# A change to a kernel

A Trainium2 kernel in Tile for eight cores. Each change is traced through the code before it is run; then its result is given, and at the end why.

## The inputs

From the reference program:

~~~python
D_MODEL = 1024
BATCH = 1
SEQ = 512
DEPTH = 1
D_MIX = D_MODEL
POOL_WIDTH = D_MIX // 4
POOL_WINDOWS = (2, 4, 8, 16)
POOL_GROUP = POOL_WIDTH // len(POOL_WINDOWS)
ATT_WIDTH = D_MIX - POOL_WIDTH
HEAD_DIM = 64
N_ATT_HEADS = ATT_WIDTH // HEAD_DIM
DILATED_GROUPS = ((128, 1), (512, 4), (2048, 16))
ATT_BLOCK = 128
N_BUCKETS = 32
MAX_DISTANCE = 2048
N_EXPERTS = 32
TOP_K = 4
D_FF = D_MODEL
SWIGLU_LIMIT = 7.0
SWIGLU_ALPHA = 1.702
MOE_BLOCK = 128
RMS_EPS = 1e-5
NEG_INF = -1e30
kernel_name = 'hybrid_pool_dilated_attn_moe'
_drawn_inputs = setup_float32
def setup_float32(seed: int = 0) -> dict:
    key = jax.random.key(0)
    ks = jax.random.split(key, 16)
    f32 = jnp.float32
    n_in = POOL_WIDTH + 3 * ATT_WIDTH
    nrm = lambda k, shape, scale: jax.random.normal(k, shape, f32) * scale
    return {
        'x': jax.random.normal(ks[0], (BATCH, SEQ, D_MODEL), f32),
        'norm1_g': 1.0 + nrm(ks[1], (DEPTH, D_MODEL), 0.05),
        'w_in': nrm(ks[2], (DEPTH, D_MODEL, n_in), D_MODEL ** -0.5),
        'pool_w': nrm(ks[3], (DEPTH, len(POOL_WINDOWS), POOL_GROUP, POOL_GROUP), POOL_GROUP ** -0.5),
        'pool_scale': 1.0 + nrm(ks[4], (DEPTH, POOL_WIDTH), 0.1),
        'rel_bias': nrm(ks[5], (N_BUCKETS, N_ATT_HEADS), 0.5),
        'w_out': nrm(ks[6], (DEPTH, D_MIX, D_MODEL), D_MIX ** -0.5),
        'norm2_g': 1.0 + nrm(ks[7], (DEPTH, D_MODEL), 0.05),
        'router_w': nrm(ks[8], (DEPTH, D_MODEL, N_EXPERTS), D_MODEL ** -0.5),
        'router_b': nrm(ks[9], (DEPTH, N_EXPERTS), 0.01),
        'w_gate_up': nrm(ks[10], (DEPTH, N_EXPERTS, D_MODEL, 2 * D_FF), D_MODEL ** -0.5),
        'b_gate_up': nrm(ks[11], (DEPTH, N_EXPERTS, 2 * D_FF), 0.02),
        'w_down': nrm(ks[12], (DEPTH, N_EXPERTS, D_FF, D_MODEL), D_FF ** -0.5),
        'b_down': nrm(ks[13], (DEPTH, N_EXPERTS, D_MODEL), 0.02),
        'final_g': 1.0 + nrm(ks[14], (D_MODEL,), 0.05),
    }
def setup_float32(seed=0):
    import zlib
    import numpy as np
    out = dict(_drawn_inputs(seed))
    spreads = {}
    factors = {'b_gate_up': 5.538, 'b_down': 6.299}
    for name, (base, spread) in spreads.items():
        noise = np.random.default_rng([zlib.crc32(name.encode()), seed]).standard_normal(out[name].shape)
        drawn = base * np.exp(spread * noise) if base else spread * noise
        out[name] = __import__('jax').numpy.asarray(drawn.astype(out[name].dtype))
    for name, factor in factors.items():
        out[name] = (out[name] * factor).astype(out[name].dtype)
    return out
def setup_inputs():
    return {k: jnp.asarray(v).astype(jnp.bfloat16) for k, v in setup_float32(0).items()}
~~~

## The kernel

This version passes the check below. Lines that stand in the diff are not repeated here, as marked.

~~~python
# ... lines 1 to 4 stand in the diff
import concourse.tile as tile
from concourse import mybir
BF = mybir.dt.bfloat16
F32 = mybir.dt.float32
HF = mybir.dt.float16
ALU = mybir.AluOpType
ACT = mybir.ActivationFunctionType
AX = mybir.AxisListType
G8 = [list(range(8))]
CORES = ("core_a", "core_b", "hbm")
# ... lines 15 to 20 stand in the diff
        "w_gate_up": (None, CORES, None, None),
        "b_gate_up": (None, CORES, None),
        "w_down": (None, CORES, None, None),
    }
def _bf(a):
    return np.asarray(a, np.float32).astype(ml_dtypes.bfloat16)
def _bias_rows():
    m = np.zeros((34, 640), np.float32)
    for j in range(639):
        delta = 511 - j
        if delta < 0:
            m[32, j] = NEG
            continue
        bucket = max(b for b, s in enumerate(BUCKET_STARTS) if s <= delta)
        m[bucket, j] = 1.0
        mult = (delta <= 128) + (delta % 4 == 0) + (delta % 16 == 0)
        if mult == 0:
            m[32, j] = NEG
        else:
            hi = float(_bf(math.log(mult)))
            m[32, j] = hi
            m[33, j] = math.log(mult) - hi
    return _bf(m)
def _pool_bands():
    out = np.zeros((8, 128, 3, 128), np.float32)
    for c in range(8):
        w = (2, 4, 8, 16)[c // 2]
        for s in range(128):
            for t in range(128):
                if 0 <= t - s < w:
                    out[c, s, 0, t] = 1.0 / min(t + 1, w)
                    out[c, s, 1, t] = 1.0 / w
                if t == s:
                    out[c, s, 0, t] -= 1.0
                    out[c, s, 1, t] -= 1.0
                if t + 128 - s < w:
                    out[c, s, 2, t] = 1.0 / w
    return _bf(out)
def _const_bf():
    eye = np.eye(128, dtype=np.float32)
    tri = np.zeros((128, 128), np.float32)
    one = np.zeros((128, 128), np.float32)
    for k in range(64):
        one[k, :] = 1.0
        for m in range(128):
# ... lines 66 to 193 stand in the diff
            DVE.memset(lw[:], 1.0)
            DVE.tensor_copy(lw[0:32, :], relc[:, h:h + 1].to_broadcast([32, 128]))
            wide = T([128, 640], HF, f"wide{h}")
            for c0, n in ((0, 512), (512, 128)):
# ... lines 198 to 238 stand in the diff
            ps = PS()
# ... lines 240 to 271 stand in the diff
            if i:
# ... lines 273 to 319 stand in the diff
            h, c = kk // 4, kk % 4
            for dup in range(2):
                PE.matmul(plg[64 * dup:64 * dup + 64, 0:32], x2t[:, c * 128 + 64 * h:c * 128 + 64 * h + 64], rwg[:, kk, :], start=kk == 0, stop=kk == 7)
        lg = T([128, 32], F32, "lg")
        DVE.scalar_tensor_tensor(lg[:], plg[:, 0:32], rstd2[:], rb[:], op0=ALU.mult, op1=ALU.add)
        v8 = T([128, 8], F32, "v8")
        DVE.max(v8[:], lg[:])
        nv = T([128, 1], F32, "nv")
        DVE.tensor_scalar(nv[:], v8[:, 0:1], -1.0, None, op0=ALU.mult)
        ex = T([128, 32], F32, "ex")
        SC.activation(ex[:], lg[:], ACT.Exp, bias=nv[:])
        em = T([128, 32], F32, "em")
        es_ = T([128, 1], F32, "es_")
        DVE.scalar_tensor_tensor(em[:], lg[:], v8[:, 3:4], ex[:], op0=ALU.is_ge, op1=ALU.mult, accum_out=es_[:])
        er = T([128, 1], F32, "er")
        DVE.reciprocal(er[:], es_[:])
# ... lines 336 to 354 stand in the diff
        PE.matmul(ppos[:, 0:32], tri[0:64, :], msk[0:64].rearrange("p r e -> p (r e)"), start=True, stop=False)
        for r in range(7):
# ... lines 357 to 363 stand in the diff
        XT = T([128, 8, 4 * CAP], BF, "XT", tag="s1")
        pg = [PS() for _ in range(8)]
        for r in range(8):
            for c in range(4):
# ... lines 368 to 395 stand in the diff
            a = T([128, 8, CAP], BF, f"act{e}")
            DVE.scalar_tensor_tensor(a[:], us[:], 1.0, sg[:], op0=ALU.add, op1=ALU.mult)
            act.append(a)
            if e == 0:
                for ee in range(4):
                    pt = PS(BF)
                    for r in range(8):
                        PE.transpose(pt[0:CAP, r * 64:(r + 1) * 64], P[0:64, r, ee, :], ident[0:64, 0:64])
                    (DVE.tensor_copy if ee % 2 else SC.copy)(gat[0:CAP, ee, :], pt[0:CAP, 0:512])
                psl = PS()
                for ee in range(4):
# ... lines 407 to 452 stand in the diff
                in_=fin[64 * h:64 * h + 64, :, :])
~~~

## The check

Each version is built for the chip and then run in the instruction-level simulator with its race detector on. The run must end, and the outputs must be finite and agree with the reference within bounds. A version can fail by a data race, a semaphore race, a deadlock, NaN or inf, wrong values, a read of memory that it has not written, or a refusal by the build. The simulator fills memory that was never written with NaN and refuses most reads of bytes that still belong to an earlier tile. Tile gives a tile its slot at its first write; tiles of one tag take their slots in the order in which the code first writes them, while other ready work may be reordered; a deadlock over slots is found when the kernel is built.

## Change 1, to the kernel above

~~~diff
--- before.py
+++ after.py
@@ -1,4 +1,5 @@
 import math
+from contextlib import ExitStack
 import ml_dtypes
 import numpy as np
 import concourse.bass as bass
@@ -15,6 +16,8 @@
 CAP = 96
 EPS = 1e-5
 NEG = -30000.0
+WBUFS = 13
+DEPTH = 4
 BUCKET_STARTS = [*range(16), 16, 22, 30, 40, 54, 73, 99, 134, 182, 246, 332, 450]
 def input_shard_spec():
     return {
@@ -66,128 +69,134 @@
             tri[k, m] = 1.0 if k < m % 64 else 0.0
     iota = np.broadcast_to(np.arange(1, CAP + 1, dtype=np.float32)[None], (128, CAP))
     return _bf(np.concatenate([eye, tri, one, iota], axis=1))
-def _const_f32():
-    eye = np.eye(128, dtype=np.float32)
-    p = np.arange(128)
-    pair = (p[:, None] % 64 == p[None] % 64).astype(np.float32) / 1024.0
-    return np.concatenate([eye, pair], axis=1)
 def kernel(tc, ins, outs):
-    nc = tc.nc
-    out = outs[0]
-    PE = nc.tensor
-    DVE = nc.vector
-    SC = nc.scalar
-    POOL = nc.gpsimd
-    SP = nc.sync
-    cbf_d = nc.inline_tensor(_const_bf(), name="cbf")
-    cf_d = nc.inline_tensor(_const_f32(), name="cf32")
-    oh_d = nc.inline_tensor(_bias_rows(), name="onehot")
-    band_d = nc.inline_tensor(_pool_bands(), name="bands")
-    pid = SP.partition_id()
-    grp = SP.snap(pid // 2)
-    odd = SP.snap(pid % 2)
-    hA = SP.snap(grp * 3 + odd * 2)
-    hB = SP.snap(grp * 3 + 1)
-    from contextlib import ExitStack
     with ExitStack() as es:
-        pool = es.enter_context(tc.sbuf_pool(name="main", bufs=1))
-        wp = es.enter_context(tc.sbuf_pool(name="wts", bufs=1))
-        psp = es.enter_context(tc.psum_pool(name="ps", bufs=8))
-        drp = es.enter_context(tc.tile_pool(name="dr", bufs=1, space=bass.MemoryType.DRAM))
-        def T(shape, dt, name, **kw):
-            return pool.tile(shape, dt, name=name, **kw)
-        def PS(dt=F32):
-            return psp.tile([128, 512 if dt == F32 else 1024], dt, tag="ps", name="ps")
+        _Kernel(tc, ins, outs, es).run()
+class _Kernel:
+    def __init__(self, tc, ins, outs, es):
+        self.tc, self.nc, self.ins, self.out = tc, tc.nc, ins, outs[0]
+        self.pool = es.enter_context(tc.sbuf_pool(name="main", bufs=1))
+        self.wp = es.enter_context(tc.sbuf_pool(name="wts", bufs=1))
+        self.psp = es.enter_context(tc.psum_pool(name="ps", bufs=8))
+        self.drp = es.enter_context(tc.tile_pool(name="dr", bufs=1, space=bass.MemoryType.DRAM))
+    def T(self, shape, dt, name, **kw):
+        return self.pool.tile(shape, dt, name=name, **kw)
+    def PS(self, dt=F32):
+        return self.psp.tile([128, 512 if dt == F32 else 1024], dt, tag="ps", name="ps")
+    def run(self):
+        with self.tc.manual_schedule(engines={mybir.EngineType.PE, mybir.EngineType.SP}):
+            self.body()
+    def exchange(self, dst, src, **pattern):
+        tc = self.tc
+        with tc.collective(replica_groups=G8, shared_outs=[dst], sems=1) as cc:
+            (s0,) = cc.sems
+            inc = cc.remote_dma_broadcast_einops(dst, src, remote_sem=s0, **pattern)
+            cc.wait_inc(s0, inc, acquire=[dst])
+    def weights(self, upto):
+        nc, tc, ins = self.nc, self.tc, self.ins
+        while self.wslot < min(upto, 24):
+            i = self.wslot
+            self.wslot += 1
+            if i < 16:
+                e, k2 = divmod(i, 4)
+                t = self.wp.tile([128, 2, 2, 1024], BF, tag="w", bufs=WBUFS, name="gu")
+                for kk in range(2):
+                    k = 2 * k2 + kk
+                    self.gu[e, k] = t[:, kk].rearrange("p a b -> p (a b)")
+                    for half in range(2):
+                        self.wdma(t[:, kk, half, :], ins["w_gate_up"][0, e, k * 128:(k + 1) * 128, half * 1024:(half + 1) * 1024])
+            else:
+                q, e2 = divmod(i - 16, 2)
+                t = self.wp.tile([128, 2, 8, 256], BF, tag="w", bufs=WBUFS, name="wd")
+                for ee in range(2):
+                    e = 2 * e2 + ee
+                    self.wd[q, e] = t[:, ee]
+                    src = ins["w_down"][0, e].rearrange("(f p) c -> p f c", p=128)
+                    for fh in range(2):
+                        self.wdma(t[:, ee, 4 * fh:4 * fh + 4, :], src[:, 4 * fh:4 * fh + 4, q * 256:(q + 1) * 256])
+    def wdma(self, dst, src):
+        d = self.nc.sync.dma_start(out=dst, in_=src)
+        if len(self.wq) >= DEPTH:
+            self.tc.add_manual_dep(d.ins, self.wq[-DEPTH].name, mybir.DependencyInfo(mybir.DependencyClass.Sync, mybir.DependencyReason.DATA), reason="pace")
+        self.wq.append(d.ins)
+    def body(self):
+        tc, nc, ins, out = self.tc, self.nc, self.ins, self.out
+        T, PS = self.T, self.PS
+        PE, DVE, SC, POOL, SP = nc.tensor, nc.vector, nc.scalar, nc.gpsimd, nc.sync
+        self.wslot, self.gu, self.wd, self.wq = 0, {}, {}, []
+        SLOW = dict(allow_slow_non_contiguous=True)
+        cbf_d = nc.inline_tensor(_const_bf(), name="cbf")
+        oh_d = nc.inline_tensor(_bias_rows(), name="onehot")
+        band_d = nc.inline_tensor(_pool_bands(), name="bands")
+        def ids(eng):
+            pid = eng.partition_id()
+            grp = eng.snap(pid // 2)
+            odd = eng.snap(pid % 2)
+            return pid, grp, odd, eng.snap(grp * 3 + odd * 2), eng.snap(grp * 3 + 1)
+        wz = T([128, 512], BF, "wz")
+        DVE.memset(wz[:], 0.0)
+        mhalf = T([128, 1], F32, "mhalf")
+        POOL.memset(mhalf[:], -0.5)
+        cbf = T([128, 128 * 3 + CAP], BF, "cbf_s")
+        SC.dma_start(out=cbf[:], in_=cbf_d[:, :])
+        rowsb = T([80, 128], BF, "rowsb")
+        SC.dma_start(out=rowsb[0:8, :], in_=ins["norm1_g"][0].rearrange("(k p) -> k p", p=128))
         xall = T([128, 4, 1024], BF, "xall", tag="s2")
-        xt = [xall[:, i, :] for i in range(4)]
         for i in range(4):
-            SP.dma_start(out=xt[i], in_=ins["x"][0, i * 128:(i + 1) * 128, :])
-        cbf = T([128, 128 * 3 + CAP], BF, "cbf_s")
-        SP.dma_start(out=cbf[:], in_=cbf_d[:, :])
-        cf = T([128, 256], F32, "cf_s")
+            SP.dma_start(out=xall[:, i, :], in_=ins["x"][0, i * 128:(i + 1) * 128, :])
         ident, tri, ones, iota = cbf[:, 0:128], cbf[:, 128:256], cbf[:, 256:384], cbf[:, 384:384 + CAP]
+        wraw = T([128, 8, 416], BF, "wraw", tag="s4")
+        win = ins["w_in"][0].rearrange("(k p) c -> p k c", p=128)
+        pid, grp, odd, hA, hB = ids(SP)
+        for o, src, n in ((0, hA * 64 + 256, 64), (64, hB * 64 + 256, 64), (128, hA * 64 + 1024, 64), (192, hB * 64 + 1024, 64),
+                          (256, hA * 64 + 1792, 64), (320, hB * 64 + odd * 32 + 1792, 32), (352, grp * 64, 64)):
+            SP.dma_start(out=wraw[:, :, o:o + n], in_=win[:, :, bass.ds(src, n)])
+        ppid, pgrp, podd, pA, pB = ids(POOL)
+        relc = T([32, 2], BF, "relc")
+        POOL.dma_start(out=relc[:, 0:1], in_=ins["rel_bias"][:, bass.ds(pA, 1)], **SLOW)
+        POOL.dma_start(out=relc[:, 1:2], in_=ins["rel_bias"][:, bass.ds(pB, 1)], **SLOW)
+        oh = T([34, 640], BF, "oh")
+        POOL.dma_start(out=oh[:], in_=oh_d[:, :])
         identh = T([128, 128], HF, "identh")
         DVE.tensor_copy(identh[:], ident)
-        identf, pair = cf[:, 0:128], cf[:, 128:256]
-        g1 = T([128, 8], BF, "g1")
-        SP.dma_start(out=g1[:], in_=ins["norm1_g"][0].rearrange("(k p) -> p k", p=128), allow_slow_non_contiguous=True)
-        wqk = T([128, 8, 256], BF, "wqk")
-        wvu = T([128, 8, 160], BF, "wvu")
-        wqkh = T([128, 8, 256], HF, "wqkh")
-        wvuh = T([128, 8, 160], HF, "wvuh")
-        win = ins["w_in"][0].rearrange("(k p) c -> p k c", p=128)
-        SP.dma_start(out=wqk[:, :, 0:64], in_=win[:, :, bass.ds(hA * 64 + 256, 64)])
-        SP.dma_start(out=wqk[:, :, 64:128], in_=win[:, :, bass.ds(hB * 64 + 256, 64)])
-        SP.dma_start(out=wqk[:, :, 128:192], in_=win[:, :, bass.ds(hA * 64 + 1024, 64)])
-        SP.dma_start(out=wqk[:, :, 192:256], in_=win[:, :, bass.ds(hB * 64 + 1024, 64)])
-        SP.dma_start(out=wvu[:, :, 0:64], in_=win[:, :, bass.ds(hA * 64 + 1792, 64)])
-        SP.dma_start(out=wvu[:, :, 64:96], in_=win[:, :, bass.ds(hB * 64 + odd * 32 + 1792, 32)])
-        SP.dma_start(out=wvu[:, :, 96:160], in_=win[:, :, bass.ds(grp * 64, 64)])
-        oh = T([34, 640], BF, "oh")
-        SP.dma_start(out=oh[:], in_=oh_d[:, :])
-        relc = T([32, 2], BF, "relc")
-        SP.dma_start(out=relc[:, 0:1], in_=ins["rel_bias"][:, bass.ds(hA, 1)], allow_slow_non_contiguous=True)
-        SP.dma_start(out=relc[:, 1:2], in_=ins["rel_bias"][:, bass.ds(hB, 1)], allow_slow_non_contiguous=True)
+        pwarm = PS()
+        for _ in range(11):
+            PE.matmul(pwarm[:], wz[:, 0:128], wz[:], start=True, stop=True)
+        g1c = T([128, 8], F32, "g1c")
+        prow = PS(BF)
+        PE.transpose(prow[:, 0:8], rowsb[0:8, :], ident[0:8, 0:8])
+        DVE.tensor_copy(g1c[:], prow[:, 0:8])
+        hT = T([128, 8, 512], HF, "hT", tag="s1")
+        for i in range(4):
+            junk = T([128, 1024], BF, "junk", bufs=1)
+            ss = T([128, 1], F32, "ss", bufs=4)
+            SC.activation(junk[:], xall[:, i, :], ACT.Square, accum_out=ss[:])
+            ms = T([128, 1], F32, "ms", bufs=4)
+            POOL.tensor_scalar(ms[:], ss[:], 1.0 / 1024.0, EPS, op0=ALU.mult, op1=ALU.add)
+            rs = T([128, 1], F32, "rs", bufs=4)
+            POOL.tensor_tensor(rs[:], ms[:], mhalf[:], op=ALU.pow)
+            hn = T([128, 1024], HF, "hn", bufs=2)
+            DVE.tensor_scalar(hn[:], xall[:, i, :], rs[:], None, op0=ALU.mult)
+            ps = PS(HF)
+            for k in range(8):
+                PE.transpose(ps[:, k * 128:(k + 1) * 128], hn[:, k * 128:(k + 1) * 128], identh[:])
+            pv = ps[:].rearrange("p (k t) -> p k t", k=8)
+            DVE.tensor_copy(hT[:, 0:4, i * 128:(i + 1) * 128], pv[:, 0:4, :])
+            SC.copy(hT[:, 4:8, i * 128:(i + 1) * 128], pv[:, 4:8, :])
+        rows2 = T([72, 128], BF, "rows2")
         band = T([128, 3, 128], BF, "band")
-        SP.dma_start(out=band[:], in_=band_d[bass.ds(pid, 1)].rearrange("a p b t -> p (a b) t"))
+        POOL.dma_start(out=band[:], in_=band_d[bass.ds(ppid, 1)].rearrange("a p b t -> p (a b) t"))
         plw = T([64, 32], BF, "plw")
-        SP.dma_start(out=plw[:], in_=ins["pool_w"][0][bass.ds(grp, 1), :, bass.ds(odd * 32, 32)].rearrange("a p d -> p (a d)"), allow_slow_non_contiguous=True)
+        POOL.dma_start(out=plw[:], in_=ins["pool_w"][0][bass.ds(pgrp, 1), :, bass.ds(podd * 32, 32)].rearrange("a p d -> p (a d)"), **SLOW)
         pscb = T([128, 1], BF, "pscb")
         DVE.memset(pscb[:], 1.0)
-        SP.dma_start(out=pscb[96:128, :], in_=ins["pool_scale"][0, bass.ds(pid * 32, 32)].rearrange("(p a) -> p a", a=1), allow_slow_non_contiguous=True)
-        SP.dma_start(out=cf[:], in_=cf_d[:, :])
+        POOL.dma_start(out=pscb[96:128, :], in_=ins["pool_scale"][0, bass.ds(ppid * 32, 32)].rearrange("(p a) -> p a", a=1), **SLOW)
         psc = T([128, 1], F32, "psc")
         DVE.tensor_copy(psc[:], pscb[:])
-        wo = T([128, 8, 1024], BF, "wo", tag="s3")
-        wod = ins["w_out"][0]
-        wo2 = wod[256:1024, :].rearrange("(p h c) n -> h c p n", p=4, h=3, c=64)
-        wos = wo[:].rearrange("q (p o) n -> q p o n", o=2)
-        SP.dma_start(out=wos[0:64, :, 0, :], in_=wo2[0])
-        SP.dma_start(out=wos[0:64, :, 1, :], in_=wo2[2])
-        SP.dma_start(out=wos[64:96, :, 0, :], in_=wo2[1, 0:32])
-        SP.dma_start(out=wos[64:96, :, 1, :], in_=wo2[1, 32:64])
-        SP.dma_start(out=wo[96:128, :, :], in_=wod[0:256, :].rearrange("(r c) n -> c r n", c=32))
-        xo = T([128, 512], BF, "xo")
-        g2b = T([128, 512], BF, "g2b")
-        gfb = T([128, 512], BF, "gfb")
-        for h in range(2):
-            hs = slice(64 * h, 64 * h + 64)
-            cs = slice(512 * h, 512 * h + 512)
-            SP.dma_start(out=xo[hs, :], in_=ins["x"][0, bass.ds(pid * 64, 64), cs])
-            SP.dma_start(out=g2b[hs, :], in_=ins["norm2_g"][0, cs].partition_broadcast(64))
-            SP.dma_start(out=gfb[hs, :], in_=ins["final_g"][cs].partition_broadcast(64))
-        g2c = T([128, 8], BF, "g2c")
-        SP.dma_start(out=g2c[:], in_=ins["norm2_g"][0].rearrange("(k p) -> p k", p=128), allow_slow_non_contiguous=True)
-        rw = T([128, 8, 32], BF, "rw")
-        SP.dma_start(out=rw[:], in_=ins["router_w"][0].rearrange("(k p) e -> p k e", p=128))
-        rb = T([128, 32], BF, "rb")
-        SP.dma_start(out=rb[:], in_=ins["router_b"][0].partition_broadcast(128))
-        bdn = T([32, 1024], BF, "bdn")
-        SP.dma_start(out=bdn[:], in_=ins["b_down"][0])
-        bgub = T([128, 4, 16], BF, "bgub")
-        for e in range(4):
-            SP.dma_start(out=bgub[:, e, :], in_=ins["b_gate_up"][0, e].rearrange("(f p) -> p f", p=128), allow_slow_non_contiguous=True)
-        gu = {}
-        wd = {}
-        for e in range(4):
-            for k2 in range(4):
-                t = wp.tile([128, 2, 2048], BF, tag="w", bufs=10, name="gu")
-                for kk in range(2):
-                    k = 2 * k2 + kk
-                    SP.dma_start(out=t[:, kk, :], in_=ins["w_gate_up"][0, e, k * 128:(k + 1) * 128, :])
-                    gu[e, k] = t[:, kk, :]
-        for q in range(2):
-            for e in range(4):
-                t = wp.tile([128, 8, 2, 256], BF, tag="w", bufs=10, name="wd")
-                src = ins["w_down"][0, e].rearrange("(f p) (h q c) -> q h p f c", p=128, h=2, q=2)
-                for h in range(2):
-                    SP.dma_start(out=t[:, :, h, :], in_=src[q, h])
-                wd[q, e] = t
-        g1f = T([128, 8], F32, "g1f")
-        DVE.tensor_copy(g1f[:], g1[:])
-        for k in range(8):
-            DVE.tensor_scalar(wqkh[:, k, :], wqk[:, k, :], g1f[:, k:k + 1], None, op0=ALU.mult)
-            DVE.tensor_scalar(wvuh[:, k, :], wvu[:, k, :], g1f[:, k:k + 1], None, op0=ALU.mult)
+        wh = T([128, 8, 416], HF, "wh", tag="s5")
+        for o, n in ((0, 256), (256, 160)):
+            for k in range(8):
+                DVE.tensor_scalar(wh[:, k, o:o + n], wraw[:, k, o:o + n], g1c[:, k:k + 1], None, op0=ALU.mult)
         tab = []
         for h in range(2):
             lw = T([34, 128], BF, f"lw{h}")
@@ -198,41 +207,47 @@
                 ps = PS()
                 PE.matmul(ps[:, :n], lw[:], oh[:, c0:c0 + n], start=True, stop=True)
                 SC.copy(wide[:, c0:c0 + n], ps[:, :n])
-            dr = drp.tile([128, 640], HF, name=f"drt{h}")
-            SC.dma_start(out=dr[:], in_=wide[:])
+            dr = self.drp.tile([128, 640], HF, name=f"drt{h}")
+            POOL.dma_start(out=dr[:], in_=wide[:])
             tb = T([128, 512], HF, f"tab{h}")
-            d = dr[:]
-            SC.dma_start(out=tb[:], in_=bass.AP(tensor=d.tensor, offset=127, ap=[[639, 128], [1, 512]]))
+            POOL.dma_start(out=tb[:], in_=bass.AP(tensor=dr[:].tensor, offset=127, ap=[[639, 128], [1, 512]]))
             tab.append(tb)
-        hT = T([128, 8, 512], HF, "hT", tag="s1")
-        epsb = T([128, 4], F32, "epsb")
-        for i in range(4):
-            junk = T([128, 1024], BF, "junk", bufs=2)
-            ss = T([128, 1], F32, "ss", bufs=4)
-            SC.activation(junk[:], xt[i], ACT.Square, accum_out=ss[:])
-            ms = T([128, 1], F32, "ms", bufs=4)
-            POOL.tensor_scalar(ms[:], ss[:], 1.0 / 1024.0, EPS, op0=ALU.mult, op1=ALU.add)
-            rs = T([128, 1], F32, "rs", bufs=4)
-            if i == 0:
-                mhalf = T([128, 1], F32, "mhalf")
-                POOL.memset(mhalf[:], -0.5)
-            POOL.tensor_tensor(rs[:], ms[:], mhalf[:], op=ALU.pow)
-            hn = T([128, 1024], HF, "hn", bufs=2)
-            DVE.tensor_scalar(hn[:], xt[i], rs[:], None, op0=ALU.mult)
-            ps = PS(HF)
-            for k in range(8):
-                PE.transpose(ps[:, k * 128:(k + 1) * 128], hn[:, k * 128:(k + 1) * 128], identh[:])
-            pv = ps[:].rearrange("p (k t) -> p k t", k=8)
-            DVE.tensor_copy(hT[:, 0:4, i * 128:(i + 1) * 128], pv[:, 0:4, :])
-            SC.copy(hT[:, 4:8, i * 128:(i + 1) * 128], pv[:, 4:8, :])
+        wo = T([128, 8, 1024], BF, "wo", tag="s3")
+        wod = ins["w_out"][0]
+        wo2 = wod[256:1024, :].rearrange("(p h c) n -> h c p n", p=4, h=3, c=64)
+        wos = wo[:].rearrange("q (p o) n -> q p o n", o=2)
+        SP.dma_start(out=wos[0:64, :, 0, :], in_=wo2[0])
+        SP.dma_start(out=wos[0:64, :, 1, :], in_=wo2[2])
+        SP.dma_start(out=wos[64:96, :, 0, :], in_=wo2[1, 0:32])
+        SP.dma_start(out=wos[64:96, :, 1, :], in_=wo2[1, 32:64])
+        SP.dma_start(out=wo[96:128, :, :], in_=wod[0:256, :].rearrange("(r c) n -> c r n", c=32))
+        self.weights(WBUFS)
+        xo = T([128, 512], BF, "xo")
+        g2b = T([128, 512], BF, "g2b")
+        gfb = T([128, 512], BF, "gfb")
+        for h in range(2):
+            hs = slice(64 * h, 64 * h + 64)
+            cs = slice(512 * h, 512 * h + 512)
+            POOL.dma_start(out=xo[hs, :], in_=ins["x"][0, bass.ds(ppid * 64, 64), cs])
+            POOL.dma_start(out=g2b[hs, :], in_=ins["norm2_g"][0, cs].partition_broadcast(64))
+        rw = T([128, 8, 32], BF, "rw")
+        POOL.dma_start(out=rows2[64:72, :], in_=ins["norm2_g"][0].rearrange("(k p) -> k p", p=128))
+        POOL.dma_start(out=rows2[0:64, :], in_=ins["b_gate_up"][0].rearrange("e (f p) -> (e f) p", p=128))
+        POOL.dma_start(out=rw[:], in_=ins["router_w"][0].rearrange("(k p) e -> p k e", p=128))
+        rb = T([128, 32], BF, "rb")
+        POOL.dma_start(out=rb[:], in_=ins["router_b"][0].partition_broadcast(128))
+        bdn = T([32, 1024], BF, "bdn")
+        POOL.dma_start(out=bdn[:], in_=ins["b_down"][0])
+        for h in range(2):
+            POOL.dma_start(out=gfb[64 * h:64 * h + 64, :], in_=ins["final_g"][512 * h:512 * h + 512].partition_broadcast(64))
         qs = T([128, 512], BF, "qs")
         ks = T([128, 512], BF, "ks")
         psq, psk = PS(), PS()
         for k in range(8):
-            PE.matmul(psq[:], wqkh[:, k, 0:128], hT[:, k, :], start=k == 0, stop=k == 7)
+            PE.matmul(psq[:], wh[:, k, 0:128], hT[:, k, :], start=k == 0, stop=k == 7)
         SC.activation(qs[:], psq[:], ACT.Copy, scale=0.125)
         for k in range(8):
-            PE.matmul(psk[:], wqkh[:, k, 128:256], hT[:, k, :], start=k == 0, stop=k == 7)
+            PE.matmul(psk[:], wh[:, k, 128:256], hT[:, k, :], start=k == 0, stop=k == 7)
         DVE.tensor_copy(ks[:], psk[:])
         vu = T([128, 4, 160], HF, "vu")
         for ih in range(2):
@@ -240,32 +255,44 @@
             for ii in range(2):
                 i = 2 * ih + ii
                 for k in range(8):
-                    PE.matmul(ps[:, ii * 160:ii * 160 + 160], hT[:, k, i * 128:(i + 1) * 128], wvuh[:, k, :], start=k == 0, stop=k == 7)
+                    PE.matmul(ps[:, ii * 160:ii * 160 + 160], hT[:, k, i * 128:(i + 1) * 128], wh[:, k, 256:416], start=k == 0, stop=k == 7)
             (DVE.tensor_copy if ih else SC.copy)(vu[:, 2 * ih:2 * ih + 2, :], ps[:, 0:320].rearrange("p (a b) -> p a b", a=2))
         mix = PS()
-        for i in range(4):
-            n = 128 * (i + 1)
-            for h in range(2):
-                rows = slice(64 * h, 64 * h + 64)
-                ps = PS()
-                PE.matmul(ps[:, :n], qs[rows, i * 128:(i + 1) * 128], ks[rows, 0:n], start=True, stop=False)
-                PE.matmul(ps[:, :n], identh[:], tab[h][:, 384 - 128 * i:512], start=False, stop=True)
-                nm = T([128, 1], F32, "nm", bufs=4)
-                DVE.tensor_reduce(nm[:], ps[:, :n], AX.X, ALU.max, negate=True)
-                pr = T([128, 512], HF, "pr", bufs=3)
-                ll = T([128, 1], F32, "ll", bufs=4)
-                SC.activation(pr[:, :n], ps[:, :n], ACT.Exp, bias=nm[:], accum_out=ll[:])
-                rl = T([128, 1], F32, "rl", bufs=4)
-                DVE.reciprocal(rl[:], ll[:])
-                DVE.tensor_scalar(pr[:, :n], pr[:, :n], rl[:], None, op0=ALU.mult)
-                pt = PS(HF)
-                for j in range(i + 1):
-                    PE.transpose(pt[:, j * 128:(j + 1) * 128], pr[:, j * 128:(j + 1) * 128], identh[:])
-                pts = T([128, 512], HF, "pts", bufs=3)
-                (DVE.tensor_copy if h else SC.copy)(pts[:, :n], pt[:, :n])
-                dv = slice(0, 64) if h == 0 else slice(64, 96)
-                for j in range(i + 1):
-                    PE.matmul(mix[dv, i * 128:(i + 1) * 128], vu[:, j, dv], pts[:, j * 128:(j + 1) * 128], start=j == 0, stop=j == i)
+        items = [(i, h) for i in range(4) for h in range(2)]
+        st = {}
+        def scores(n):
+            i, h = items[n]
+            w = 128 * (i + 1)
+            rows = slice(64 * h, 64 * h + 64)
+            ps = PS()
+            PE.matmul(ps[:, :w], qs[rows, i * 128:(i + 1) * 128], ks[rows, 0:w], start=True, stop=False)
+            PE.matmul(ps[:, :w], identh[:], tab[h][:, 384 - 128 * i:512], start=False, stop=True)
+            nm = T([128, 1], F32, "nm", bufs=4)
+            DVE.tensor_reduce(nm[:], ps[:, :w], AX.X, ALU.max, negate=True)
+            pr = T([128, 512], HF, "pr", bufs=4)
+            ll = T([128, 1], F32, "ll", bufs=4)
+            SC.activation(pr[:, :w], ps[:, :w], ACT.Exp, bias=nm[:], accum_out=ll[:])
+            rl = T([128, 1], F32, "rl", bufs=4)
+            DVE.reciprocal(rl[:], ll[:])
+            DVE.tensor_scalar(pr[:, :w], pr[:, :w], rl[:], None, op0=ALU.mult)
+            st[n] = pr
+        def transposes(n):
+            i, h = items[n]
+            w = 128 * (i + 1)
+            pr = st[n]
+            pt = PS(HF)
+            for j in range(i + 1):
+                PE.transpose(pt[:, j * 128:(j + 1) * 128], pr[:, j * 128:(j + 1) * 128], identh[:])
+            pts = T([128, 512], HF, "pts", bufs=3)
+            (DVE.tensor_copy if h else SC.copy)(pts[:, :w], pt[:, :w])
+            st[n] = pts
+        def values(n):
+            i, h = items[n]
+            dv = slice(0, 64) if h == 0 else slice(64, 96)
+            for j in range(i + 1):
+                PE.matmul(mix[dv, i * 128:(i + 1) * 128], vu[:, j, dv], st[n][:, j * 128:(j + 1) * 128], start=j == 0, stop=j == i)
+        for n in range(3):
+            scores(n)
         psb = PS()
         for i in range(4):
             PE.matmul(psb[0:64, i * 128:(i + 1) * 128], vu[:, i, 96:160], band[:, 0 if i == 0 else 1, :], start=True, stop=i == 0)
@@ -273,47 +300,62 @@
                 PE.matmul(psb[0:64, i * 128:(i + 1) * 128], vu[:, i - 1, 96:160], band[:, 2, :], start=False, stop=True)
         pooled = T([64, 512], HF, "pooled")
         SC.copy(pooled[:], psb[0:64, :])
-        PE.matmul(mix[96:128, :], plw[:], pooled[:], start=True, stop=True, tile_position=(0, 96))
+        for n in range(8):
+            transposes(n)
+            if n + 3 < 8:
+                scores(n + 3)
+            if n == 2:
+                PE.matmul(mix[96:128, :], plw[:], pooled[:], start=True, stop=True, tile_position=(0, 96))
+            if n:
+                values(n - 1)
+        values(7)
         mine = T([128, 8, 64], HF, "mine")
-        DVE.tensor_scalar(mine[:], mix[:].rearrange("p (s t) -> p s t", s=8), psc[:], None, op0=ALU.mult)
+        mixv = mix[:].rearrange("p (s t) -> p s t", s=8)
+        DVE.tensor_scalar(mine[:], mixv, psc[:], None, op0=ALU.mult)
         rec = T([128, 8, 64], HF, "rec")
-        with tc.collective(replica_groups=G8, shared_outs=[rec[:]], sems=1) as cc:
-            (s0,) = cc.sems
-            inc = cc.remote_dma_broadcast_einops(rec[:], mine[:], remote_sem=s0, rearrange="R P S F -> S P R F")
-            cc.wait_inc(s0, inc, acquire=[rec[:]])
+        self.exchange(rec[:], mine[:], rearrange="R P S F -> S P R F")
+        identf = T([128, 128], F32, "identf")
+        POOL.tensor_copy(identf[:], ident)
+        pair = T([128, 2, 64], F32, "pair")
+        POOL.tensor_tensor(pair[:, 0, :], identf[:, 0:64], identf[:, 64:128], op=ALU.add)
+        POOL.tensor_scalar(pair[:, 0, :], pair[:, 0, :], 1.0 / 1024.0, None, op0=ALU.mult)
+        POOL.tensor_copy(pair[:, 1, :], pair[:, 0, :])
+        pairv = pair[:].rearrange("p a b -> p (a b)")
+        prow = PS(BF)
+        PE.transpose(prow[:, 0:72], rows2[:], ident[0:72, 0:72])
+        cols = T([128, 72], F32, "cols")
+        SC.copy(cols[:], prow[:, 0:72])
+        rwg = T([128, 8, 32], F32, "rwg")
+        POOL.tensor_tensor(rwg[:], rw[:], cols[:, 64:72].unsqueeze(2).to_broadcast([128, 8, 32]), op=ALU.mult)
         px = PS()
         for r in range(8):
             for h in range(2):
                 PE.matmul(px[64 * h:64 * h + 64, :], rec[:, r, :], wo[:, r, 512 * h:512 * h + 512], start=r == 0, stop=r == 7)
         x2 = T([128, 512], F32, "x2")
         DVE.tensor_tensor(x2[:], px[:], xo[:], op=ALU.add)
-        def rstd_of(src, name):
-            junk2 = T([128, 512], BF, "junk2")
-            s1 = T([128, 1], F32, name + "s")
-            SC.activation(junk2[:], src, ACT.Square, accum_out=s1[:])
+        junk2 = T([128, 512], BF, "junk2")
+        def rstd_of(cols_, name):
             pp = PS()
-            PE.matmul(pp[:, 0:1], pair, s1[:], start=True, stop=True)
+            for n_, c_ in enumerate(cols_):
+                PE.matmul(pp[:, 0:1], pairv, c_, start=n_ == 0, stop=n_ == len(cols_) - 1)
             s2 = T([128, 1], F32, name + "m")
             DVE.tensor_scalar(s2[:], pp[:, 0:1], EPS, None, op0=ALU.add)
-            r = T([128, 1], F32, name + "r")
-            POOL.tensor_tensor(r[:], s2[:], mhalf[:], op=ALU.pow)
-            return r
-        rstd2 = rstd_of(x2[:], "n2")
+            r_ = T([128, 1], F32, name + "r")
+            POOL.tensor_tensor(r_[:], s2[:], mhalf[:], op=ALU.pow)
+            return r_
+        s1 = T([128, 1], F32, "n2s")
+        SC.activation(junk2[:], x2[:], ACT.Square, accum_out=s1[:])
+        pxt = PS()
+        for c in range(2):
+            PE.transpose(pxt[:, c * 128:(c + 1) * 128], x2[:, c * 128:(c + 1) * 128], identf[:])
+        rstd2 = rstd_of([s1[:]], "n2")
         h2 = T([128, 512], BF, "h2")
         DVE.scalar_tensor_tensor(h2[:], x2[:], rstd2[:], g2b[:], op0=ALU.mult, op1=ALU.mult)
         every = T([128, 8, 512], BF, "every", tag="s2")
-        with tc.collective(replica_groups=G8, shared_outs=[every[:]], sems=1) as cc:
-            (s0,) = cc.sems
-            inc = cc.remote_dma_broadcast_einops(every[:], h2[:], remote_sem=s0, repeat="R p f -> S p R f")
-            cc.wait_inc(s0, inc, acquire=[every[:]])
-        g2f = T([128, 8], F32, "g2f")
-        DVE.tensor_copy(g2f[:], g2c[:])
-        rwg = T([128, 8, 32], F32, "rwg")
-        DVE.tensor_tensor(rwg[:], rw[:], g2f[:].unsqueeze(2).to_broadcast([128, 8, 32]), op=ALU.mult)
-        pxt = PS()
-        for c in range(4):
-            PE.transpose(pxt[:, c * 128:(c + 1) * 128], x2[:, c * 128:(c + 1) * 128], identf)
-        x2t = T([128, 512], F32, "x2t")
+        self.exchange(every[:], h2[:], repeat="R p f -> S p R f")
+        for c in range(2, 4):
+            PE.transpose(pxt[:, c * 128:(c + 1) * 128], x2[:, c * 128:(c + 1) * 128], identf[:])
+        x2t = T([128, 512], F32, "x2t", tag="hn", bufs=2)
         SC.copy(x2t[:], pxt[:])
         plg = PS()
         for kk in range(8):
@@ -336,19 +378,7 @@
         gates = T([128, 8, 4], BF, "gates")
         DVE.tensor_scalar(gates[:], em[:].rearrange("p (s e) -> p s e", s=8), er[:], None, op0=ALU.mult)
         gall = T([128, 8, 4], BF, "gall")
-        with tc.collective(replica_groups=G8, shared_outs=[gall[:]], sems=1) as cc:
-            (s0,) = cc.sems
-            inc = cc.remote_dma_broadcast_einops(gall[:], gates[:], remote_sem=s0, rearrange="R P S F -> S P R F")
-            cc.wait_inc(s0, inc, acquire=[gall[:]])
-        pgt = PS(BF)
-        PE.transpose(pgt[0:32, 0:128], gates[:].rearrange("p s e -> p (s e)"), ident)
-        gtt = T([32, 128], BF, "gtt")
-        SC.copy(gtt[:], pgt[0:32, 0:128])
-        pbd = PS()
-        for h in range(2):
-            PE.matmul(pbd[64 * h:64 * h + 64, :], gtt[:, 0:64], bdn[:, 512 * h:512 * h + 512], start=True, stop=True)
-        x2b = T([128, 512], F32, "x2b")
-        DVE.tensor_tensor(x2b[:], pbd[:], x2[:], op=ALU.add)
+        self.exchange(gall[:], gates[:], rearrange="R P S F -> S P R F")
         msk = T([128, 8, 4], BF, "msk")
         DVE.tensor_scalar(msk[:], gall[:], 0.0, None, op0=ALU.is_gt)
         ppos = PS()
@@ -357,7 +387,7 @@
             PE.matmul(ppos[:, 4 * (r + 1):32], ones[0:64, :], msk[0:64, r:r + 1, :].to_broadcast([64, 7 - r, 4]), start=False, stop=r == 6)
         posm = T([128, 8, 4], F32, "posm")
         DVE.scalar_tensor_tensor(posm[:].rearrange("p r e -> p (r e)"), ppos[:, 0:32], 1.0, msk[:].rearrange("p r e -> p (r e)"), op0=ALU.add, op1=ALU.mult)
-        P = T([128, 8, 4, CAP], BF, "P")
+        P = T([128, 8, 4, CAP], BF, "P", tag="s4")
         for r in range(8):
             for e in range(4):
                 DVE.tensor_scalar(P[:, r, e, :], iota, posm[:, r, e:e + 1], None, op0=ALU.is_equal)
@@ -368,28 +398,28 @@
                 for h in range(2):
                     hs = slice(64 * h, 64 * h + 64)
                     PE.matmul(pg[4 * h + c][:, 0:4 * CAP], every[hs, r, c * 128:(c + 1) * 128], P[hs, r].rearrange("p e s -> p (e s)"), start=r == 0, stop=r == 7)
-        for k in range(8):
-            (DVE.tensor_copy if k % 2 else SC.copy)(XT[:, k, :], pg[k][:, 0:4 * CAP])
-        bgu = T([128, 4, 16], F32, "bgu")
-        POOL.tensor_copy(bgu[:], bgub[:])
+        for k in (0, 4, 1, 5, 2, 6, 3, 7):
+            (DVE.tensor_copy if k < 4 else SC.copy)(XT[:, k, :], pg[k][:, 0:4 * CAP])
         act = []
-        gat = T([128, 4, 512], BF, "gat")
+        gat = T([128, 4, 512], BF, "gat", tag="s5")
         gsl = T([128, 4], F32, "gsl")
+        x2b = T([128, 512], F32, "x2b", tag="junk")
         for e in range(4):
-            gs = T([128, 8, CAP], BF, "gs", bufs=2)
-            us = T([128, 8, CAP], BF, "us", bufs=2)
+            gs = T([128, 8, CAP], BF, "gs", bufs=1)
+            us = T([128, 8, CAP], BF, "us", bufs=1)
             for fh in range(2):
                 pgt_, pup_ = PS(), PS()
                 for ff in range(4):
                     f = fh * 4 + ff
                     o = slice(ff * CAP, (ff + 1) * CAP)
                     for k in range(8):
-                        PE.matmul(pgt_[:, o], gu[e, k][:, f * 128:(f + 1) * 128], XT[:, k, e * CAP:(e + 1) * CAP], start=k == 0, stop=k == 7)
-                    DVE.tensor_scalar(gs[:, f, :], pgt_[:, o], bgu[:, e, f:f + 1], 7.0, op0=ALU.add, op1=ALU.min)
+                        PE.matmul(pgt_[:, o], self.gu[e, k][:, f * 128:(f + 1) * 128], XT[:, k, e * CAP:(e + 1) * CAP], start=k == 0, stop=k == 7)
+                    DVE.tensor_scalar(gs[:, f, :], pgt_[:, o], cols[:, e * 16 + f:e * 16 + f + 1], 7.0, op0=ALU.add, op1=ALU.min)
                     for k in range(8):
-                        PE.matmul(pup_[:, o], gu[e, k][:, 1024 + f * 128:1024 + (f + 1) * 128], XT[:, k, e * CAP:(e + 1) * CAP], start=k == 0, stop=k == 7)
-                    SC.activation(us[:, f, :], pup_[:, o], ACT.Identity, bias=bgu[:, e, 8 + f:9 + f])
-            sg = T([128, 8, CAP], BF, "sg", bufs=2)
+                        PE.matmul(pup_[:, o], self.gu[e, k][:, 1024 + f * 128:1024 + (f + 1) * 128], XT[:, k, e * CAP:(e + 1) * CAP], start=k == 0, stop=k == 7)
+                    SC.activation(us[:, f, :], pup_[:, o], ACT.Identity, bias=cols[:, e * 16 + 8 + f:e * 16 + 9 + f])
+            self.weights(WBUFS + 4 * (e + 1))
+            sg = T([128, 8, CAP], BF, "sg", bufs=1)
             SC.activation(sg[:], gs[:], ACT.Sigmoid, scale=1.702)
             DVE.tensor_tensor(sg[:], sg[:], gs[:], op=ALU.mult)
             DVE.tensor_scalar(us[:], us[:], 7.0, -7.0, op0=ALU.min, op1=ALU.max)
@@ -407,46 +437,63 @@
                     for r in range(8):
                         PE.matmul(psl[0:CAP, ee:ee + 1], P[0:64, r, ee, :], gall[0:64, r, ee:ee + 1], start=r == 0, stop=r == 7)
                 DVE.tensor_copy(gsl[0:CAP, :], psl[0:CAP, 0:4])
-        x3 = T([128, 512], F32, "x3")
-        yg = T([128, 4, 2, 512], BF, "yg", tag="s2")
-        sndt = T([128, 2, 8, 256], BF, "snd", tag="s3")
-        snd = [sndt[:, q] for q in range(2)]
-        rcv = [T([128, 8, 256], BF, f"rcv{q}") for q in range(2)]
-        for q in range(2):
+                pgt = PS(BF)
+                PE.transpose(pgt[0:32, 0:128], gates[:].rearrange("p s e -> p (s e)"), ident)
+                gtt = T([32, 128], BF, "gtt")
+                SC.copy(gtt[:], pgt[0:32, 0:128])
+                pbd = PS()
+                for h in range(2):
+                    PE.matmul(pbd[64 * h:64 * h + 64, :], gtt[:, 0:64], bdn[:, 512 * h:512 * h + 512], start=True, stop=True)
+                DVE.tensor_tensor(x2b[:], pbd[:], x2[:], op=ALU.add)
+        self.weights(24)
+        x3 = T([128, 512], F32, "x3", tag="hn", bufs=2)
+        s3 = T([128, 2], F32, "n3s")
+        px3 = None
+        rs = T([128, 8, 8, 2, 64], BF, "rs", tag="s3")
+        snd = [rs[:, q] for q in range(4)]
+        rcv = [rs[:, 4 + q] for q in range(4)]
+        def reduce(q):
+            h, a = divmod(q, 2)
+            hs = slice(64 * h, 64 * h + 64)
+            cs = slice(256 * a, 256 * a + 256)
+            for kk in range(2):
+                for r in range(8):
+                    PE.matmul(px3[hs, 256 * a + 128 * kk:256 * a + 128 * kk + 128], rcv[q][:, r, kk, :], ident, start=r == 0, stop=r == 7)
+            DVE.tensor_tensor(x3[hs, cs], px3[hs, cs], x2b[hs, cs], op=ALU.add)
+            SC.activation(junk2[hs, cs], x3[hs, cs], ACT.Square, accum_out=s3[hs, a:a + 1])
+        pend = None
+        for q in range(4):
+            po = [PS(), PS()]
+            def combine(q_, e_, yg_, po_):
+                for kk in range(2):
+                    PE.matmul(po_[kk][:], yg_[0:CAP, kk * 128:(kk + 1) * 128], gat[0:CAP, e_, :], start=e_ == 0, stop=e_ == 3)
+                if e_ == 3:
+                    DVE.tensor_copy(snd[q_][:, :, 0, :], po_[0][:].rearrange("p (s t) -> p s t", s=8))
+                    SC.copy(snd[q_][:, :, 1, :], po_[1][:].rearrange("p (s t) -> p s t", s=8))
+                    self.exchange(rcv[q_], snd[q_], rearrange="R P S a b -> S P R a b")
             for e in range(4):
                 py = PS()
                 for f in range(8):
-                    PE.matmul(py[0:CAP, :].rearrange("p (h c) -> p h c", h=2), act[e][:, f, :], wd[q, e][:, f], start=f == 0, stop=f == 7)
+                    PE.matmul(py[0:CAP, 0:256], act[e][:, f, :], self.wd[q, e][:, f, :], start=f == 0, stop=f == 7)
+                yg = T([128, 256], BF, "yg", bufs=3)
                 if e % 2:
-                    DVE.tensor_scalar(yg[0:CAP, e, q, :], py[0:CAP, :], gsl[0:CAP, e:e + 1], None, op0=ALU.mult)
+                    DVE.tensor_scalar(yg[0:CAP, :], py[0:CAP, 0:256], gsl[0:CAP, e:e + 1], None, op0=ALU.mult)
                 else:
-                    SC.activation(yg[0:CAP, e, q, :], py[0:CAP, :], ACT.Copy, scale=gsl[0:CAP, e:e + 1])
-        for q in range(2):
-            for s2 in range(4):
-                po = PS()
-                for ss_ in range(2):
-                    s = 2 * s2 + ss_
-                    for e in range(4):
-                        for h in range(2):
-                            PE.matmul(po[64 * h:64 * h + 64, ss_ * 256:(ss_ + 1) * 256], gat[0:CAP, e, s * 64:(s + 1) * 64], yg[0:CAP, e, q, h * 256:(h + 1) * 256], start=e == 0, stop=e == 3)
-                (DVE.tensor_copy if s2 % 2 else SC.copy)(snd[q][:, 2 * s2:2 * s2 + 2, :], po[:].rearrange("p (a b) -> p a b", a=2))
-            with tc.collective(replica_groups=G8, shared_outs=[rcv[q][:]], sems=1) as cc:
-                (s0,) = cc.sems
-                inc = cc.remote_dma_broadcast_einops(rcv[q][:], snd[q], remote_sem=s0, rearrange="R P S F -> S P R F")
-                cc.wait_inc(s0, inc, acquire=[rcv[q][:]])
-        for q in range(2):
-            pr_ = PS()
-            for r in range(8):
-                PE.matmul(pr_[:, 0:256], ident, rcv[q][:, r, :], start=r == 0, stop=r == 7)
-            DVE.tensor_tensor(x3[:, q * 256:(q + 1) * 256], pr_[:, 0:256], x2b[:, q * 256:(q + 1) * 256], op=ALU.add)
-        rstd3 = rstd_of(x3[:], "n3")
+                    SC.activation(yg[0:CAP, :], py[0:CAP, 0:256], ACT.Copy, scale=gsl[0:CAP, e:e + 1])
+                if pend:
+                    combine(*pend)
+                pend = (q, e, yg, po)
+            if q == 1:
+                px3 = PS()
+            if q >= 1:
+                reduce(q - 1)
+        combine(*pend)
+        reduce(3)
+        rstd3 = rstd_of([s3[:, 0:1], s3[:, 1:2]], "n3")
         y = T([128, 512], BF, "y")
         DVE.scalar_tensor_tensor(y[:], x3[:], rstd3[:], gfb[:], op0=ALU.mult, op1=ALU.mult)
-        fin = T([128, 8, 512], BF, "fin", tag="s1")
-        with tc.collective(replica_groups=G8, shared_outs=[fin[:]], sems=1) as cc:
-            (s0,) = cc.sems
-            inc = cc.remote_dma_broadcast_einops(fin[:], y[:], remote_sem=s0, repeat="R p f -> S p R f")
-            cc.wait_inc(s0, inc, acquire=[fin[:]])
+        fin = T([128, 8, 512], BF, "fin", tag="s2")
+        self.exchange(fin[:], y[:], repeat="R p f -> S p R f")
         for h in range(2):
             (SP if h else SC).dma_start(
                 out=out[0].rearrange("(r t) (h c) -> h t r c", r=8, h=2)[h],
~~~

### Trace

1. Hunks in order.
   - Imports; `WBUFS = 13`, `DEPTH = 4`.
   - `_const_f32` is removed and the body moves into a class under `manual_schedule` for PE and SP. `weights` streams 24 tiles through tag "w"; `wdma` adds pacing edges.
   - Small loads move to POOL/SC queues. `wraw`/`wh` (tags s4, s5) replace four tiles; `rowsb`/`rows2` with PE transposes replace strided loads; eleven warm-up matmuls.
   - Attention becomes a three-ahead pipeline over `st`, `pr` (4), `pts` (3).
   - `identf`, `pair` and `rwg` are built on POOL; `pxt` is split; `x2t` and `x3` take tag "hn", `x2b` takes "junk".
   - `P` takes s4, `gat` s5, and the `pbd` block moves into e == 0.
   - Down-projection runs in four quarters with transposed output, `rs` (tag s3) holding send and receive, and `px3` reducing; `fin` takes s2.

2. Weight ring. Tile i ≥ 13 needs tile i − 13 released. First `self.weights(WBUFS)` writes 0..12. After e=0, upto 17: tiles 13..16 need 0..3, which are `gu[0, *]`, whose last matmuls precede in PE order. After e=1, upto 21: tiles 17..20 need 4..7 (expert 1). After e=2, min(25, 24): tiles 21..23 need 8..10 (expert 2). `gu[3, *]` is tiles 12..15: tile 12 is in the first batch and 13..15 were issued after e=0. `wd` is tiles 16..23, `q, e2 = divmod(i - 16, 2)`, giving q 0..3 and both expert pairs. No slot waits on a later PE instruction, so manual order on SP and PE makes no cycle.

3. Pacing: `add_manual_dep(d.ins, self.wq[-DEPTH].name, ...)` runs before the append, so DMA 4 names DMA 0, DMA 5 names DMA 1. Each edge joins a DMA to one already issued on the same queue; read as the new one depending on the old, it is acyclic.

4. Space. Do 13 tiles of 8192 B fit? They take 106496. Tags s1 8192, s2 8192, s3 16384, s4 6656, s5 6656: 46080. Input phase: wz 1024, cbf 960, rowsb and rows2 512, oh 1280, identh 256, junk 2048, hn 4096, band 768, plw 64, lw 512, wide 2560, tab 2048: 16128. Loads xo/g2b/gfb 3072, rw 512, rb 64, bdn 2048: 5696. Attention qs/ks 2048, vu 1280, pr 4096, pts 3072, pooled/mine/rec 3072: 13568. Then identf and pair 1024, cols 288, rwg 1024, x2 2048, junk2 1024, h2 1024: 6432. Routing lg/ex/em 384, gates/gall/msk/posm 320: 704. MoE gs/us/sg 4608, act 6144, gtt 256, yg 1536, y 1024: 13568. About forty narrow columns at 32 B: near 1280. Total 209952. The Trainium skill's SBUF page gives about 208 KiB usable, 212992 B. Some 3 KiB remain.

5. Shared tags. `junk` 1024 bf16 and `x2b` 512 fp32 are both 2048 B; `hn`, `x2t`, `x3` likewise. Write order in "hn": four hn, then x2t, then x3; hn readers are the early transposes and x2t's are the `plg` matmuls, all finishing earlier in PE order. P needs wraw read by the `wh` multiplies; gat needs wh read by the q/k/v matmuls; rs needs wo read by `px`; fin needs `every` read by `pg`. All precede.

6. First reads. `g1c` comes from a transpose of `rowsb[0:8]`, filled by the SC DMA. `rows2` rows 0..63 hold (e f) and 64..71 the norm gain; both are loaded before `PE.transpose(prow[:, 0:72], rows2[:], ...)`. So `cols[:, e*16+f]` is the gate bias, `e*16+8+f` the up bias, and 64..71 replaces g2. `wraw` pieces 0, 64, 128, 192, 256, 320 (32 wide), 352 (64 wide) fill 416. `pair`: `identf[:, 0:64] + identf[:, 64:128]` is 1 where p % 64 equals m, scaled and duplicated, equal to the old constant. POOL touches only SBUF operands here, so the PSUM ban for GpSimd is respected.

7. Attention pipeline. Scores 0,1,2 fill three `pr`; trip n=0 transposes 0, then scores 3 takes the fourth; n=1 scores 4 reuses pr 0, already transposed. Trip n=7 issues no score, then `values(6)`, `values(7)`. `st[n]` is pr until `transposes(n)` makes it pts; `values` only follows that. Live pts are two of three. `mix` is first written by `values(0)` at n=1. The pooled matmul at n=2 writes partitions 96..127. Could its start bit spoil an open sum? The Trainium skill's PSUM page limits the clear to bank × written quadrants; quadrant 3 belongs to it alone, and each value group closes before the next in its quadrants.

8. PSUM slots. `po` tiles are called early but first written in combine(q, 0), after py(q, 1). Peak live: px3, two po, a few py, below 8; old po drain on DVE and SC. `pg` needs all eight: pxt, pp, plg and ppos are consumed by then, and pgt/pbd now come afterwards.

9. Quarters. `combine` for (q, 3) and its exchange occur during q+1 at e=0; `reduce(q - 1)` comes at the end of q, thus after exchange q−1. q=1 creates px3 and reduces 0; q=3 reduces 2; the tail combines (3,3) and reduces 3. Every rcv is received before its read through `cc.wait_inc(..., acquire=[dst])`.

10. Layout. po[kk] is yg's 128 columns transposed against 512 tokens, so snd is [c, s, kk, t]. Reduce: lhsT `rcv[q][:, r, kk, :]` [128, 64], rhs ident, out 64 tokens × 128 columns at 256a + 128kk, partitions 64h. q*256 = 512h + 256a, matching x3 and x2b. yg and gat are read only on 0:CAP, written there. The second kk start in px3 clears bits, not the finished columns' data.

11. One tile for send and receive: does exchange q touch others' bytes? `rs[:, q]` and `rs[:, 4 + q]` are separate 2048 B ranges; peers write only the latter, announced through `shared_outs=[dst]`. How peers learn of readiness lies in the collective helper and is not printed.

12. Norm sums: s3 columns 0 and 1 are each written for both halves before `rstd_of`; its two-matmul accumulation adds them. `pxt` columns 2 and 3 follow in one bank without accumulation.

13. Riskiest is the remote write into `rcv` within the slot that wo held, closed by the `px` matmuls preceding the snd writes and by `acquire=[dst]`; next, the 3 KiB space margin. No fault was met; the forecast is a pass.

Verdict before the run: it passes the check (chance of passing: 80 in 100).

### Result

The version passed the check.

## Why change 1 passed

A near version was refused by the build:

~~~text
ValueError: Not enough space for pool "wts" with 96 kb per partition, max_allocated=0 in MemoryType.SB. There was 74.8125 kb per partition left
Pool allocated at kernel.py:96
~~~

From that version to this one:

~~~diff
--- before.py
+++ after.py
@@ -17,5 +17,5 @@
 EPS = 1e-5
 NEG = -30000.0
-WBUFS = 12
+WBUFS = 13
 DEPTH = 4
 BUCKET_STARTS = [*range(16), 16, 22, 30, 40, 54, 73, 99, 134, 182, 246, 332, 450]
@@ -146,5 +146,5 @@
             SP.dma_start(out=xall[:, i, :], in_=ins["x"][0, i * 128:(i + 1) * 128, :])
         ident, tri, ones, iota = cbf[:, 0:128], cbf[:, 128:256], cbf[:, 256:384], cbf[:, 384:384 + CAP]
-        wraw = T([128, 8, 416], BF, "wraw")
+        wraw = T([128, 8, 416], BF, "wraw", tag="s4")
         win = ins["w_in"][0].rearrange("(k p) c -> p k c", p=128)
         pid, grp, odd, hA, hB = ids(SP)
@@ -194,5 +194,5 @@
         psc = T([128, 1], F32, "psc")
         DVE.tensor_copy(psc[:], pscb[:])
-        wh = T([128, 8, 416], HF, "wh")
+        wh = T([128, 8, 416], HF, "wh", tag="s5")
         for o, n in ((0, 256), (256, 160)):
             for k in range(8):
@@ -356,5 +356,5 @@
         for c in range(2, 4):
             PE.transpose(pxt[:, c * 128:(c + 1) * 128], x2[:, c * 128:(c + 1) * 128], identf[:])
-        x2t = T([128, 512], F32, "x2t")
+        x2t = T([128, 512], F32, "x2t", tag="hn", bufs=2)
         SC.copy(x2t[:], pxt[:])
         plg = PS()
@@ -388,5 +388,5 @@
         posm = T([128, 8, 4], F32, "posm")
         DVE.scalar_tensor_tensor(posm[:].rearrange("p r e -> p (r e)"), ppos[:, 0:32], 1.0, msk[:].rearrange("p r e -> p (r e)"), op0=ALU.add, op1=ALU.mult)
-        P = T([128, 8, 4, CAP], BF, "P")
+        P = T([128, 8, 4, CAP], BF, "P", tag="s4")
         for r in range(8):
             for e in range(4):
@@ -402,7 +402,7 @@
             (DVE.tensor_copy if k < 4 else SC.copy)(XT[:, k, :], pg[k][:, 0:4 * CAP])
         act = []
-        gat = T([128, 4, 512], BF, "gat")
+        gat = T([128, 4, 512], BF, "gat", tag="s5")
         gsl = T([128, 4], F32, "gsl")
-        x2b = T([128, 512], F32, "x2b")
+        x2b = T([128, 512], F32, "x2b", tag="junk")
         for e in range(4):
             gs = T([128, 8, CAP], BF, "gs", bufs=1)
@@ -447,9 +447,10 @@
                 DVE.tensor_tensor(x2b[:], pbd[:], x2[:], op=ALU.add)
         self.weights(24)
-        x3 = T([128, 512], F32, "x3")
+        x3 = T([128, 512], F32, "x3", tag="hn", bufs=2)
         s3 = T([128, 2], F32, "n3s")
         px3 = None
-        snd = [T([128, 8, 2, 64], BF, "snd", bufs=4) for q in range(4)]
-        rcv = [T([128, 8, 2, 64], BF, f"rcv{q}") for q in range(4)]
+        rs = T([128, 8, 8, 2, 64], BF, "rs", tag="s3")
+        snd = [rs[:, q] for q in range(4)]
+        rcv = [rs[:, 4 + q] for q in range(4)]
         def reduce(q):
             h, a = divmod(q, 2)
@@ -470,5 +471,5 @@
                     DVE.tensor_copy(snd[q_][:, :, 0, :], po_[0][:].rearrange("p (s t) -> p s t", s=8))
                     SC.copy(snd[q_][:, :, 1, :], po_[1][:].rearrange("p (s t) -> p s t", s=8))
-                    self.exchange(rcv[q_][:], snd[q_][:], rearrange="R P S a b -> S P R a b")
+                    self.exchange(rcv[q_], snd[q_], rearrange="R P S a b -> S P R a b")
             for e in range(4):
                 py = PS()
~~~

Space is where this version could most easily have broken. The near version, with `WBUFS = 12`, needed 96 kb for pool "wts" and found 74.8125 kb left, so it was 21.1875 kb short. With 13 tiles of 8192 B the need becomes 104 kb, so the untagged layout would miss by 29.1875 kb.

The differing lines recover that space by sharing slots. `rs` under tag "s3" takes over the slot of `wo` and removes four `snd` and four `rcv` of 2 kb each, 16 kb. `P` joins `wraw` in "s4" (6 kb saved), `gat` joins `wh` in "s5" (4 kb), `x2b` joins "junk" (2 kb), and `x2t` and `x3` join "hn" (4 kb). That is 32 kb, leaving 2.8125 kb once 13 tiles are placed. The limit is the builder's message; the sizes come from the code.

The sharing is sound because each earlier tenant is finished: `wraw` after the `wh` multiplies, `wh` after the q/k/v matmuls, `wo` after `px`, `junk` and `hn` after the first norm. Peers write only `rs[:, 4 + q]`. The `wait_inc` call itself executes nothing and holds no engine; `acquire=[dst]` makes this core's reads of `rcv` in `reduce` wait for the count.

On a chip. No chip run of this version is shown, and a pass in the simulator leaves that open.

The trace in hindsight. Step 4 decided it, with steps 5 and 11 on the reused slots. Its sum of 209952 B leaves 3040 B of 212992; the message implies 2.8125 kb, 2880 B, so the estimate was 160 B off. Step 8 holds: `P` is built from `posm`, which reads `ppos`, so `ppos` is consumed before `pg`. It did not say that, with `pg` on all eight slots, the next PSUM tiles, `pgt_` and `pup_`, wait for XT copies to drain. Step 13 gives `acquire=[dst]` too much: it makes this core's later accesses of `rcv` wait, and does not hold a peer's write into the old slot of `wo`. Step 11 left peer readiness to the unprinted helper, and step 3 assumed the edge direction; the pass settles peer readiness for the simulator only.

To carry over. When a change deepens a weight ring and pays for it by putting late tiles under early tiles' tags, add up the pool in bytes against the builder's figure, and for each shared tag find the last use of the old tile, read or write, before the first write of the new one.
